# A change to a kernel

A Trainium2 kernel in raw Bass. Each change is traced through the code before it is run; then its result is given, and at the end why.

## The inputs

From the reference program:

~~~python
D_MODEL = 2048
BATCH = 1
SEQ = 256
DEPTH = 1
DEC_BATCH = 8
DEC_SEQ = 4
PAST_LEN = 256
PAGE_SIZE = 128
HEAD_DIM = 128
N_HEADS = D_MODEL // HEAD_DIM
H_A = N_HEADS // 2
H_M = N_HEADS - H_A
W_A = H_A * HEAD_DIM
W_M = H_M * HEAD_DIM
MIX_WIDTH = W_A + W_M
QK_M = 2 * W_M
N_IN = 3 * W_A + H_A + QK_M + 2 * W_M + 2 * H_M
D_FF = 128 * ((8 * D_MODEL // 3 + 127) // 128)
CONV_W = 4
MLSTM_CHUNK = 64
Q_BLOCK = 128
EPS = 1e-6
ATTN_SCALE = HEAD_DIM ** -0.5
kernel_name = 'fox_mlstm_parallel_heads_macaron_step'
~~~

The reference program's inputs, by name, type and shape:

~~~text
x_prompt: float32 [1, 256, 2048]
x_sample: float32 [8, 4, 2048]
cache_k: float32 [1, 20, 128, 8, 128]
cache_v: float32 [1, 20, 128, 8, 128]
cache_logf: float32 [1, 20, 128, 8]
state_conv: float32 [1, 8, 3, 2048]
state_C: float32 [1, 8, 8, 128, 128]
state_n: float32 [1, 8, 8, 128]
state_m: float32 [1, 8, 8]
page_table: int32 [8, 2]
g_ffn1: float32 [1, 2048]
w1_gate: float32 [1, 2048, 5504]
w1_up: float32 [1, 2048, 5504]
w1_down: float32 [1, 5504, 2048]
g_mix: float32 [1, 2048]
w_in: float32 [1, 2048, 7192]
b_fox_f: float32 [1, 8]
b_m_i: float32 [1, 8]
b_m_f: float32 [1, 8]
conv_w: float32 [1, 4, 2048]
conv_b: float32 [1, 2048]
g_q: float32 [1, 128]
g_k: float32 [1, 128]
g_out_a: float32 [1, 8, 128]
g_out_m: float32 [1, 8, 128]
w_out: float32 [1, 2048, 2048]
g_ffn2: float32 [1, 2048]
w2_gate: float32 [1, 2048, 5504]
w2_up: float32 [1, 2048, 5504]
w2_down: float32 [1, 5504, 2048]
~~~

## The kernel

This version passes the check below. Parts that the changes do not touch are left out, as marked.

~~~python
from contextlib import ExitStack
import concourse.bass as bass
from concourse import mybir
from concourse.alu_op_type import AluOpType as ALU
F32 = mybir.dt.float32
F32R = mybir.dt.float32r
I32 = mybir.dt.int32
ACT = mybir.ActivationFunctionType
AX = mybir.AxisListType
P = 128
D = 2048
KD = D // P
TP = 256
# ... lines 14 to 16 left out
T = TP + SM
H = 8
HD = 128
NPG = 2
CHUNK = 23
# ... lines 22 to 37 left out
class Group:
    def __init__(self, turn, index, nk, real, tiles):
        self.turn, self.index, self.real, self.tiles = turn, index, real, tiles
        self.turns = nk // SLOTS
        self.width = P * len(tiles)
def plan():
    turn, index, out = 0, 0, {}
# ... lines 45 to 47 left out
    swiglu = [("gu{}c", 1, KD, KD, gate_up_c), ("gu{}a", 5, KD, KD, gate_up), ("down{}a", 2, 24, CHUNK, plain),
              ("gu{}b", 5, KD, KD, gate_up), ("down{}b", 2, 20, 20, plain)]
    mixer = [("in_a", 4, KD, KD, plain[:6]), ("in_m", 4, KD, KD, plain), ("out", 2, KD, KD, plain)]
    for n, part in ((0, swiglu), (0, mixer), (1, swiglu)):
        for name, count, nk, real, tiles in part:
            out[name.format(n)] = Group(turn, index, nk, real, tiles)
# ... lines 54 to 56 left out
def build(nc, A, O):
# ... lines 58 to 60 left out
    def sem(name):
        if name not in sems:
            sems[name] = ctx.enter_context(nc.semaphore(name))
        return sems[name]
    def area(side):
        scope = ExitStack()
        return scope, lambda name, shape, dt=F32: scope.enter_context(nc.sbuf_tensor(name, shape, dt, side=side))
    def twin(side, alloc, name, shape):
        scope, s_ = area(side)
        with scope:
            rounded = s_(name + "_r", shape, F32R)
        return alloc(name, shape), rounded
    ctx.enter_context(nc.allow_non_contiguous_dma(reason="a few small transposed state vectors"))
    keep, t_ = area("left")
    ctx.enter_context(keep)
    ident, ones = t_("ident", [P, P]), t_("ones", [P, P])
# ... lines 77 to 90 left out
    w_gates = t_("w_gates", [P, KD, 3 * H])
# ... lines 92 to 96 left out
    X = t_("X", [P, KD, T])
    w_raw = t_("w_raw", [P, SLOTS, UW])
    w_hi, w_lo = t_("w_hi", [P, SLOTS, UW], F32R), t_("w_lo", [P, SLOTS, UW], F32R)
    sq, sq_r = twin("left", t_, "sq", [P, 2, T])
    xt = t_("xt", [P, 2, T])
    root, root_r = sq[0:H, :, :], sq_r[0:H, :, :]
    rs, rs_r = twin("left", t_, "rs", [P, 2, T])
    rsx = t_("rsx", [P, T])
    x_sq, x_acc = (sq[:, 0, :], sq[:, 1, :]), xt[:, 1, :]
    sq_ring = [sq[:, 0, :], sq[:, 1, :], xt[:, 0, :], xt[:, 1, :]]
    root_parts = rs_r[0:H, :, :], root_r
    gates_row = rs[0:3 * H, 0, :]
    ps = ctx.enter_context(nc.psum_tensor("ps", [P, NBANK, 512], F32))
    V_FFN, V_MIX, V_CB, V_CW, V_GQ, V_GK, V_GA, V_GM = (0, 32), 16, 48, 64, 128, 129, 130, 138
    scope, l_ = area("left")
    with scope:
        x_rows, vec_rows = l_("x_rows", [P, 3, D]), l_("vec_rows", [P, 2, P])
        g1_rows, lower = l_("g1_rows", [KD, P]), l_("lower", [P, P])
    def operand_memory(name):
        scope, r_ = area("right")
        with scope:
            return r_(name + "_hi", [P, KD, T], F32R), r_(name + "_lo", [P, KD, T], F32R)
    x0 = operand_memory("x0")
    xm_hi, xm_lo = operand_memory("xm")
    y_hi, y_lo = operand_memory("y")
    right_side, r_ = area("right")
    kmn = r_("kmn", [P, 2, H * HD])
    kms = r_("kms", [P, H * HD])
    v_seq = r_("v_seq", [P, H, 2, HD])
    C = r_("C", [P, 2, NB, HD])
    Ws, qw, qn = r_("Ws", [SM, H, SM]), r_("qw", [P, H, 2, SM]), r_("qn", [P, H, SM])
    Wt = r_("Wt", [P, 2, 384])
    Cp = r_("Cp", [P, 2, HD])
    kws, vws = qn, Cp[:, :, :].rearrange("p r (h s) -> p (r h) s", s=SM)
    C_ring = [C[:, 0, :, :], C[:, 1, :, :]] + [w_raw[:, i, :].rearrange("p (b e) -> p b e", b=NB) for i in (2, 3)]
    def swiglu_memory(n):
        scope, l_ = area("left")
        with scope:
# ... lines 135 to 142 stand in the diff
    with scope_mixer:
        ya = m_("ya", [P, H, T])
        scope, l_ = area("left")
        with scope:
# ... lines 147 to 155 stand in the diff
            nl_new = l_("nl_new", [SM, NB * SM])
            scope_p, p_ = area("left")
            with scope_p:
                lt = p_("lt", [P, 3, 3, 2 * H])
                w_gates_hi, w_gates_lo = (p_(n, [P, KD, 3 * H], F32R) for n in ("w_gates_hi", "w_gates_lo"))
            scope_p, p_ = area("left")
            with scope_p:
                Sm, PT = p_("Sm", [P, 2, 384]), p_("PT", [P, 2, 384])
            qz = nl_past
            pz, out_rows = kpT[:, 0, :].rearrange("p (r n) -> p r n", r=4), kpT[:, 1, 0:2 * HD]
            flat = [x[:, :, :].rearrange("p h t -> p (h t)") for x in (qa, ka)]
            v_page = ([kn[:, i, :] for i in range(3)] + [page[:, (NB * NPG + i) % 3, :] for i in range(3)]
                      + [x[:, i * H * HD:(i + 1) * H * HD] for x in flat for i in range(2)])
            VRING = len(v_page)
            PTs, PTn = l_("PTs", [P, 512]), l_("PTn", [SM, 256])
            Ps = l_("Ps", [P, 2, T])
        scope, l_ = area("left")
        with scope:
            ext = l_("ext", [P, 2 * H, EXTW])
            vm, om = l_("vm", [P, H, T]), l_("om", [P, H, T])
            vmn = l_("vmn", [P, 3, H, HD + 1])
            conv_rows = l_("conv_rows", [27, QK])
            conv_last = l_("conv_last", [P, 2 * H, 27])
            r_row, nR_row, m_row, ws_row, em_row = (l_(n, [H, T]) for n in ("r_row", "nR_row", "m_row", "ws_row", "em_row"))
            (b_all, b_all_r), (R_all, R_all_r) = (twin("left", l_, n, [P, T]) for n in ("b_row", "R_row"))
            b_row, R_row = b_all[0:H, :], R_all[0:H, :]
            nR_parts = R_all_r, b_all_r
            counts = l_("counts", [P, TP])
            k_sums = l_("k_sums", [P, H, NB])
            m0 = l_("m0", [H, NB])
            s_rows = l_("s_rows", [H, 3, SM])
            scope_c, c_ = area("left")
            with scope_c:
                conv_acc = c_("conv_acc", [P, 2, EXTW])
            s_all = l_("s_all", [P, H, 3, SM])
            nat = l_("nat", [P, 6, H])
            n_rows = l_("n_rows", [NB * H, 2, HD])
            n0T, n_new = l_("n0T", [P, NB * H]), l_("n_new", [P, 1 + NB, H])
    right_side.close()
    mem.append(swiglu_memory(1))
    scope, l_ = area("left")
    with scope:
        y_rows = l_("y_rows", [P, 3, D])
# ... lines 199 to 205 left out
    def wait_bank(eng, g, turn, gi, b):
        n = len(g.tiles)
# ... lines 208 to 212 left out
    def x_final(eng, i, t):
        if i == 0:
            eng.wait_ge(sem("xT_copied"), t + 1)
# ... lines 216 to 223 left out
    def _(sp):
        def load_turn(turn, slots, parts, fresh=False):
            for s in slots:
# ... lines 227 to 229 left out
                for c, src in parts(s):
                    sp.dma_start(w_raw[:, s, c:c + src.shape[-1]], src).then_inc(w_loaded[s], 32 // len(parts(s)))
        def load_group(g, turn, unit_src, start=0):
# ... lines 233 to 237 left out
        def load_swiglu(n):
# ... lines 239 to 253 left out
            with sp.Fori(0, 5) as i:
                load_group(g, i * g.turns + g.turn, gate_up(i * 512 + CHUNK * P, 512))
            g = groups[f"down{n}b"]
            with sp.Fori(0, 2) as i:
                load_group(g, i * g.turns + g.turn, down(CHUNK, i * UW))
# ... lines 259 to 338 left out
    def _(pool):
        nc.gpsimd.memset(ones[:, :], 1.0).then_inc(pool_const, 1)
        nc.gpsimd.memset(ident[:, :], 0.0).then_inc(pool_const, 1)
        pool.wait_ge(pool_const, 2)
        nc.gpsimd.affine_select(out=upper[:, :], in_=ones[:, :], compare_op=ALU.is_ge, fill=0.0, base=0,
                                pattern=[[1, P]], channel_multiplier=-1)
        nc.gpsimd.affine_select(out=lower[:, :], in_=ones[:, :], compare_op=ALU.is_ge, fill=0.0, base=0,
                                pattern=[[-1, P]], channel_multiplier=1)
        nc.gpsimd.affine_select(out=block4[:, :].rearrange("p (b t) -> p b t", t=TS),
                                in_=ones[0:SM, 0:SM].rearrange("p (b t) -> p b t", t=TS), compare_op=ALU.is_ge,
# ... lines 349 to 356 left out
        nc.gpsimd.affine_select(out=strip[:, :], in_=ones[:, 0:4], compare_op=ALU.is_ge, fill=0.0, base=0,
# ... lines 358 to 375 left out
        for c, name in enumerate(("b_fox_f", "b_m_f", "b_m_i")):
            small(b_gates[:, c * H:(c + 1) * H], A[name].to_broadcast([P, H]))
        small(pages_sb[:, :], A["page_table"].rearrange("b n -> (b n)").unsqueeze(0))
# ... lines 379 to 432 left out
    TILE0 = {f"gu{n}{part}": 43 * n + f for n in (0, 1) for part, f in (("c", 0), ("a", 3), ("b", CHUNK))}
    HID0 = {"c": 0, "a": 3, "b": 0}
    NGRP = {"c": 1, "a": 5, "b": 5}
    EARLY = KD // 2
    @block.scalar
    def _(act):
# ... lines 439 to 446 left out
                    split_hi(turn + kt, s, g.width)
            split_pair(turn + n, 0, after)
        def split_pair(turn, s, width):
            split_hi(turn, s, width)
            split_hi(turn, s + 1, width)
        def split_groups(g, n, after, last=False):
            split_turns(g, g.turn, n * g.turns, after)
            if not last:
                split_pair(g.turn + n * g.turns, 2, after)
        def square(i, src):
            if i >= 4:
                act.wait_ge(sem("sum_done"), i - 3)
            nc.scalar.activation(sq_ring[i % 4], src, ACT.Square).then_inc(sem("sq_ready"), 1)
        def operand_hi(t, dst):
            act.wait_ge(sem("xn_tmp"), t + 1)
            nc.scalar.copy(dst[:, t, :], xt[:, t % 2, :]).then_inc(sem("xn_hi"), 1)
        def x_hi(i, t):
            x_final(act, i, t)
            gain = (V_FFN[0], V_MIX, V_FFN[1])[i] + t
            nc.scalar.activation(X_OP[i][0][:, t, :], X[:, t, :], ACT.Copy,
                                 scale=vecs[:, gain:gain + 1]).then_inc(sem("xn_hi"), 1)
        def x_square(i, t):
            x_final(act, i, t)
            if t >= 3:
                act.wait_ge(sem("x_added"), (KD - 1) * i + t - 2)
            elif i >= 1:
                act.wait_ge(sem("x_added"), (KD - 1) * i)
            nc.scalar.activation(x_acc if t == 0 else x_sq[t % 2], X[:, t, :], ACT.Square).then_inc(sem("x_squared"), 1)
        def sqrt(i, out, src):
            act.wait_ge(sem("mean_ready"), i + 1)
            nc.scalar.activation(out, src, ACT.Sqrt).then_inc(sem("sqrt_ready"), 1)
        def first_group(i, g):
            for kt in range(1, g.turns):
                if i == 0:
# ... lines 481 to 495 stand in the diff
                        x_hi(i, t)
            sqrt((0, 1, 4)[i], rsx[:, :], rs[:, 0, :])
        def last_half(i, g, after):
            turn0 = g.turn + g.turns
            for kt in range(1, g.turns):
                for pair in range(2):
                    split_pair(turn0 + kt, 2 * pair, g.width)
                    j, n = 2 * kt - 2 + pair, 2 * g.turns - 2
                    for t in range(j * EARLY // n, (j + 1) * EARLY // n):
                        x_hi(i, t)
                        x_square(i, t)
            split_pair(turn0 + g.turns, 0, after)
            split_pair(turn0 + g.turns, 2, after)
        def swiglu(n):
            gate = mem[n]["gate"]
            for part in "cab":
                g = groups[f"gu{n}{part}"]
                t0 = TILE0[f"gu{n}{part}"]
                def silus(i):
                    for j in range(len(g.tiles) // 2):
                        act.wait_ge(sem("gate_scaled"), i * 4 + (t0 + j + 1))
                        nc.scalar.activation(gate[:, j, :], gate[:, j, :], ACT.Silu).then_inc(sem("silu_ready"), 1)
                if part == "c":
                    first_group(2 * n, g)
                    split_pair(g.turn + g.turns, 0, UW)
                    silus(0)
                    split_pair(g.turn + g.turns, 2, UW)
                    continue
                with act.Fori(0, NGRP[part]) as i:
                    turn0 = i * g.turns + g.turn
                    split_turns(g, turn0, g.turns, UW)
                    silus(i)
                    split_pair(turn0 + g.turns, 2, UW)
                if part == "a":
# ... lines 530 to 543 left out
        nc.scalar.activation(rsx[:, 0:1], ones[:, 0:1], ACT.Copy)
# ... lines 545 to 561 left out
        for i in range(1, 4):
            turn0 = g.turn + i * g.turns
            for kt in range(g.turns):
# ... lines 565 to 590 left out
                if i == 3 and kt == 0:
                    sqrt(2, root, rs[0:H, :, :])
# ... lines 593 to 691 left out
        sqrt(3, root, rs[0:H, :, :])
        for t in range(KD):
# ... lines 694 to 704 left out
    def _(dve):
        chain = [0]
        def link(ins):
            chain[0] += 1
            ins.then_inc(sem("dve_chain"), 1)
            dve.wait_ge(sem("dve_chain"), chain[0])
        def split_lo(turn, slot, width):
            dve.wait_ge(w_hi_ready, turn * SLOTS + (slot + 1))
            nc.vector.tensor_tensor(w_lo[:, slot, 0:width], w_raw[:, slot, 0:width], w_hi[:, slot, 0:width].bitcast(F32),
                                    ALU.subtract).then_inc(w_lo_ready, 1)
        def split_turns(g, turn, n, after):
            with dve.Fori(1, n) as kt:
                for s in range(SLOTS):
                    split_lo(turn + kt, s, g.width)
            split_pair(turn + n, 0, after)
        def split_pair(turn, s, width):
            split_lo(turn, s, width)
            split_lo(turn, s + 1, width)
        def rsqrt_mean(i, y, v, tmp, src, width):
            nc.vector.tensor_scalar(v, src, 1.0 / width, EPS, ALU.mult, ALU.add).then_inc(sem("mean_ready"), 1)
            dve.wait_ge(sem("sqrt_ready"), i + 1)
            link(nc.vector.reciprocal(y, y))
            link(nc.vector.tensor_tensor(tmp, y, y, ALU.mult))
            link(nc.vector.scalar_tensor_tensor(tmp, v, -0.5, tmp, ALU.mult, ALU.mult))
            return nc.vector.scalar_tensor_tensor(y, tmp, 1.5, y, ALU.add, ALU.mult)
        def head_norm(j, x, gain):
            dve.wait_ge(sem("spread_done"), j + 1)
            bank = j % 2 + (6 if j < 2 * H else 1)
            return lambda out: nc.vector.scalar_tensor_tensor(out, x, gain, ps[:, bank, 0:T], ALU.mult, ALU.mult)
        def parts(x, hi, lo):
            link(nc.vector.tensor_copy(hi, x))
            return nc.vector.tensor_tensor(lo, x, hi.bitcast(F32), ALU.subtract)
        def operand_lo(t, dst_hi, dst_lo):
            dve.wait_ge(sem("xn_hi"), 32 + t + 1)
            nc.vector.tensor_tensor(dst_lo[:, t, :], xt[:, t % 2, :], dst_hi[:, t, :].bitcast(F32),
                                    ALU.subtract).then_inc(sem("xn_ready"), 1)
        def x_lo(i, t):
            dve.wait_ge(sem("xn_hi"), (0, 16, 48)[i] + t + 1)
            gain = (V_FFN[0], V_MIX, V_FFN[1])[i] + t
# ... lines 744 to 753 stand in the diff
                dve.wait_ge(sem("x_added"), (KD - 1) * i + t - 1)
            if t >= 1:
# ... lines 756 to 772 stand in the diff
                    for t in range(4 * kt + 4, 4 * kt + 8):
                        x_lo(i, t)
                if i >= 1 and kt < 3:
                    for t in range(EARLY + 4 * kt - 4, EARLY + 4 * kt):
                        x_lo(i, t)
            if i == 0:
                dve.wait_ge(sem("vecT_done"), 1)
                link(nc.vector.tensor_copy(vecs[:, KD:146], ps[:, 6, KD:146]))
                nc.vector.tensor_copy(seq_half[:, :], ps[:, 6, 160:162])
                dve.wait_ge(pool_const, 6)
                nc.vector.tensor_tensor(seq_rows[:, :].rearrange("p (g j t) -> p g j t", g=2, j=4),
                                        ps[:, 6, 192:224].rearrange("p (g j t) -> p g j t", g=2, j=4),
                                        strip[:, :].unsqueeze(1).unsqueeze(3).to_broadcast([P, 2, 4, TS]), ALU.mult)
                nc.vector.tensor_scalar(gq_scaled[:, :], vecs[:, V_GQ:V_GQ + 1], SCALE, None, ALU.mult)
            dve.wait_ge(sem("x_summed"), i + 1)
            link(rsqrt_mean((0, 1, 4)[i], rsx[:, :], rs[:, 0, :], xt[:, 0, :], ps[:, 7, 0:T], D))
        def last_half(i, g, scale, after):
            turn0 = g.turn + g.turns
            for kt in range(1, g.turns):
                for pair in range(2):
                    split_pair(turn0 + kt, 2 * pair, g.width)
                    j, n = 2 * kt - 2 + pair, 2 * g.turns - 2
                    for t in range(j * EARLY // n, (j + 1) * EARLY // n):
                        x_lo(i, t)
                        x_add(i, t)
            split_pair(turn0 + g.turns, 0, after)
            residual(g, 1, scale)
            split_pair(turn0 + g.turns, 2, after)
        def first_half(g, scale):
            split_turns(g, g.turn, g.turns, UW)
            residual(g, 0, scale)
            split_pair(g.turn + g.turns, 2, UW)
        def swiglu(n):
            hid_hi, hid_lo = mem[n]["hid"]
            gate, up = mem[n]["gate"], mem[n]["up"]
            for part in "cab":
                g = groups[f"gu{n}{part}"]
                t0, f0, nj = TILE0[f"gu{n}{part}"], HID0[part], len(g.tiles) // 2
# ... lines 811 to 819 left out
                def hidden(i):
# ... lines 821 to 825 left out
                    for j in range(nj):
                        dve.wait_ge(sem("hid_made"), i * 4 + (t0 + j + 1))
                        nc.vector.tensor_scalar(hid_hi[:, i * 4 + (f0 + j), :], up[:, j, :], 1.0, None,
                                                ALU.mult).then_inc(sem("hid_hi_ready"), 1)
                    for j in range(nj):
                        dve.wait_ge(sem("hid_hi_ready"), i * 4 + (t0 + j + 1))
                        nc.vector.tensor_tensor(hid_lo[:, i * 4 + (f0 + j), :], up[:, j, :],
                                                hid_hi[:, i * 4 + (f0 + j), :].bitcast(F32),
# ... lines 834 to 854 left out
            d = groups[f"down{n}b"]
            first_half(d, 0.5)
            if n == 0:
                last_half(1, d, 0.5, groups["in_a"].width)
            else:
                split_turns(d, d.turn + d.turns, d.turns, UW)
                residual(d, 1, 0.5)
        def residual(g, half, scale):
            for b in range(NBANK):
                wait_bank(dve, g, half * g.turns + g.turn, half + g.index, b)
                x = X[:, half * NBANK + b, :]
                nc.vector.scalar_tensor_tensor(x, ps[:, b, 0:T], scale, x, ALU.mult, ALU.add).then_inc(banks_free, 1)
        nc.vector.memset(neg_ones[:, :], -1.0)
        nc.vector.memset(mask_q[:, P:2 * P], 0.0)
        nc.vector.memset(G[:, :, :], 0.0)
        dve.wait_ge(pool_const, 4)
        nc.vector.tensor_scalar(neg_upper[:, :], upper[:, :], -1.0, None, ALU.mult)
        for c in (0, 2 * P):
            nc.vector.tensor_scalar(mask_q[:, c:c + P], lower[:, :], -1.0, BIG, ALU.add, ALU.mult)
        nc.vector.tensor_scalar(tri_r[:, :], upper[:, :], -1.0, BIG, ALU.add, ALU.mult)
        nc.vector.tensor_copy(ident_r[:, :], ident[:, :])
        nc.vector.tensor_tensor(head_rows[:, :], ident[:, 0:H], ident[:, SM:SM + H], ALU.add)
        nc.vector.tensor_tensor(upper4[:, :], upper[0:SM, 0:SM], block4[:, :], ALU.mult)
        link(nc.vector.tensor_tensor(lower4[:, :], lower[0:SM, 0:SM], block4[:, :], ALU.mult))
        nc.vector.tensor_scalar(neg_upper4[:, :], upper4[:, :], -1.0, None, ALU.mult)
        nc.vector.tensor_scalar(mask4_q[:, :], lower4[:, :], -1.0, BIG, ALU.add, ALU.mult)
        nc.vector.tensor_scalar(mask4_t[:, :], upper4[:, :], -1.0, BIG, ALU.add, ALU.mult)
        nc.vector.tensor_copy(spread[:, :].rearrange("p (j s) -> p j s", j=4),
                              ident[0:SM, 0:SM].unsqueeze(1).to_broadcast([SM, 4, SM]))
        link(nc.vector.memset(one_hot[:, :, :], 0.0))
        for h in range(H):
            nc.vector.memset(one_hot[:, h, h:h + 1], 1.0)
        nc.vector.tensor_copy(sel[:, :, :], ident[:, 0:H].unsqueeze(2).to_broadcast([P, H, P])).then_inc(banks_free, NBANK)
        g = groups["gu0c"]
# ... lines 889 to 902 stand in the diff
        nc.vector.tensor_tensor(w_gates_lo[:, :, :], w_gates[:, :, :], w_gates_hi[:, :, :].bitcast(F32),
                                ALU.subtract).then_inc(sem("w_gates_split"), 1)
        g = groups["in_a"]
        split_pair(g.turn + g.turns, 0, g.width)
        e, a, z, gf = lt[:, 1, :, :], lt[:, 0, :, :], lt[:, 2, :, :], G[:, :, 0:2 * H]
        def gates_to_rows():
            dve.wait_ge(sem("gates_done"), 1)
            nc.vector.tensor_tensor(gates_row[:, :], ps[0:3 * H, 6, 0:T], rsx[0:3 * H, :], ALU.mult).then_inc(
                sem("gates_row_ready"), 1)
        def gates_biased():
            dve.wait_ge(sem("gates_t_done"), 1)
            nc.vector.tensor_tensor(G[:, 0:2, :], ps[:, 7, 0:48].rearrange("p (t g) -> p t g", t=2),
                                    b_gates[:, :].unsqueeze(1).to_broadcast([P, 2, 3 * H]), ALU.add)
            link(nc.vector.tensor_tensor(G[0:SM, 2, :], ps[0:SM, 7, 48:72], b_gates[0:SM, :], ALU.add))
            nc.vector.scalar_tensor_tensor(a, gf, -1.0, gf, ALU.mult, ALU.max).then_inc(sem("abs_ready"), 1)
        def log1p_begin():
            dve.wait_ge(sem("abs_exp"), 1)
            link(nc.vector.tensor_scalar(a, e, 2.0, None, ALU.add))
            link(nc.vector.reciprocal(a, a))
            link(nc.vector.tensor_tensor(e, e, a, ALU.mult))
            link(nc.vector.tensor_tensor(z, e, e, ALU.mult))
            link(nc.vector.tensor_scalar(a, z, 1.0 / 17, None, ALU.mult))
        def log1p_end():
            for c in range(15, 1, -2):
                link(nc.vector.scalar_tensor_tensor(a, a, 1.0 / c, z, ALU.add, ALU.mult))
            link(nc.vector.scalar_tensor_tensor(e, a, 1.0, e, ALU.add, ALU.mult))
            link(nc.vector.tensor_scalar(z, gf, 0.0, None, ALU.min))
            nc.vector.scalar_tensor_tensor(LF[:, :, :], e, -2.0, z, ALU.mult, ALU.add).then_inc(sem("lf_ready"), 1)
# ... lines 931 to 945 stand in the diff
                dst, j = (qa, ka, ya)[(6 * i + b) // H], (6 * i + b) % H
# ... lines 947 to 952 stand in the diff
            for kt in range(g.turns):
                if kt >= 1:
                    split_pair(turn0 + kt, 2, g.width)
                if i == 1 and kt == 1:
                    gates_to_rows()
                if i == 1 and kt == 3:
                    log1p_end()
                if i == 3 and kt == 2:
                    k_norm(6)
                    k_norm(7)
                    for h in range(4):
                        q_norm(h)
                if i == 3 and kt == 3:
                    for h in range(4, H):
                        q_norm(h)
                    c_out()
                split_pair(turn0 + kt + 1, 0, g.width if (i, kt) != (3, g.turns - 1) else UW)
                if i == 1 and kt == 1:
                    gates_biased()
                if i == 1 and kt == 2:
                    log1p_begin()
                if i == 3 and kt == 0:
                    head_roots()
                if i == 3 and kt == 1:
                    for h in range(6):
                        k_norm(h)
            in_a_out(i)
            split_pair(turn0 + g.turns, 2, g.width if i < 3 else UW)
        def s_mask(h):
            dve.wait_ge(sem("s_done"), h + 1)
            b = h % 2
            if h >= 2:
                dve.wait_ge(sem("pt_done"), h - 1)
            for q, c0, c1 in ((0, 0, P), (1, P, 384)):
                link(nc.vector.tensor_tensor(Sm[:, b, c0:c1], ps[:, b, c0:c1], mask_q[:, c0:c1], ALU.add))
                link(nc.vector.tensor_reduce(mx[:, b, q:q + 1], Sm[:, b, c0:c1], AX.X, ALU.max))
# ... lines 989 to 1004 left out
        def queries_apart(b):
            if b >= 2:
                dve.wait_ge(sem("sT_done"), NPG * (b - 1))
            nc.vector.tensor_tensor(
                qz[:, b % 2, :].rearrange("p (h g q) -> p h g q", h=H, g=NB),
                qa[:, :, TP:T].rearrange("p h (g q) -> p h g q", g=NB),
                one_hot[:, b, 0:NB].unsqueeze(1).unsqueeze(3).to_broadcast([P, H, NB, TS]), ALU.mult).then_inc(sem("qz_ready"), 1)
# ... lines 1012 to 1025 left out
        nc.vector.tensor_scalar(nl_new[:, :].rearrange("p (h s) -> p h s", h=H),
                                LF[0:SM, 2, 0:H].unsqueeze(2).to_broadcast([SM, H, SM]), -1.0, None, ALU.mult)
        dve.wait_ge(sem("lf_past_loaded"), 16 * NB * NPG)
        dve.wait_ge(sem("sT_done"), NB * NPG)
        for c in range(NPG):
            last = nc.vector.tensor_scalar(
                nl_past[:, c, :].rearrange("p (h b q) -> p h b q", b=NB, h=H),
                lf_past[:, :, :].rearrange("p (b c) h -> p h b c", c=NPG)[:, :, :, c].unsqueeze(3)
                .to_broadcast([P, H, NB, TS]), -1.0, None, ALU.mult)
        last.then_inc(sem("nl_ready"), 1)
        dve.wait_ge(sem("sample_logits"), 1)
        nc.vector.tensor_reduce(mx[:, 0, :], ps[:, 6, :].rearrange("p (g s) -> p g s", g=2), AX.X, ALU.max)
        link(nc.vector.tensor_reduce(mx[:, 1, :], ps[:, 5, 0:2 * SM].rearrange("p (g s) -> p g s", g=2), AX.X, ALU.max))
# ... lines 1039 to 1047 left out
        for p in range(NB * NPG):
# ... lines 1049 to 1051 left out
            nc.vector.tensor_tensor(
                pz[:, p % 4, :].rearrange("p (h b q) -> p h b q", h=H, b=NB),
                PTs[:, c * 256:(c + 1) * 256].rearrange("p (h b q) -> p h b q", h=H, b=NB),
                one_hot[:, b, 0:NB].unsqueeze(1).unsqueeze(3).to_broadcast([P, H, NB, TS]), ALU.mult).then_inc(sem("pz_ready"), 1)
# ... lines 1056 to 1075 left out
        nc.vector.tensor_tensor(ws_row[:, TP:T].rearrange("h (b t) -> h b t", t=TS), r_s,
                                R_s[:, :, TS - 1].unsqueeze(2).to_broadcast([H, NB, TS]),
                                ALU.subtract).then_inc(sem("rows_sum"), 1)
        nc.vector.tensor_tensor(s_rows[:, 0, :].rearrange("h (b t) -> h b t", t=TS),
                                m0[:, :].unsqueeze(2).to_broadcast([H, NB, TS]), R_s,
# ... lines 1081 to 1083 left out
        ins = nc.vector.tensor_copy(s_rows[:, 2, :], ws_row[:, TP:T])
        ins.then_inc(sem("s_rows_ready"), 1)
        dve.wait_ge(sem("s_rows_ready"), 1)
        parts(nR_row[:, :], *(x[0:H, :] for x in nR_parts))
# ... lines 1088 to 1155 left out
        for i in range(4):
            t, half = i // 2, i % 2
            dve.wait_ge(sem("kT_done"), 6 + i + 1)
            nc.vector.tensor_tensor(
                kmn[:, t, half * 512:(half + 1) * 512].rearrange("p (h d) -> p h d", h=4),
                ps[:, i, :].rearrange("p (h d) -> p h d", h=4),
                nat[:, 3 + t, 4 * half:4 * half + 4].unsqueeze(2).to_broadcast([P, 4, HD]), ALU.mult).then_inc(sem("kw_ready"), 1)
        for i in range(2):
            dve.wait_ge(sem("vsT_done"), i + 1)
            nc.vector.tensor_tensor(
                v_seq[:, 4 * i:4 * i + 4, :, :],
                ps[:, 7 - i, :].rearrange("p (h e) -> p h e", h=4).unsqueeze(2).to_broadcast([P, 4, 2, HD]),
                seq_half[:, :].unsqueeze(1).unsqueeze(3).to_broadcast([P, 4, 2, HD]), ALU.mult).then_inc(sem("v_seq_ready"), 1)
# ... lines 1169 to 1176 left out
        link(nc.vector.tensor_tensor(Ws[:, :, :], s_all[0:SM, :, 1, :], mask4_t[:, :].unsqueeze(1).to_broadcast([SM, H, SM]), ALU.add))
        nc.vector.tensor_tensor(Ws[:, :, :], Ws[:, :, :], nat[0:SM, 2, :].unsqueeze(2).to_broadcast([SM, H, SM]),
                                ALU.add).then_inc(sem("ws_logits"), 1)
        weights(0)
        nc.vector.tensor_reduce(k_sums[:, :, :], kws[:, :, :].rearrange("p h (x t) -> p h x t", t=TS), AX.X, ALU.add)
# ... lines 1182 to 1188 left out
        for i in range(2):
            ins = nc.vector.tensor_tensor(
                qn[:, :, halves[i]].rearrange("p h (b t) -> p h b t", t=TS),
                qw[:, :, i, halves[i]].rearrange("p h (b t) -> p h b t", t=TS),
                n0T[:, 32 * i:32 * (i + 1)].rearrange("p (b h) -> p h b", h=H).unsqueeze(3).to_broadcast([P, H, 4, TS]),
# ... lines 1194 to 1242 left out
        link(rsqrt_mean(3, root, rs[0:H, :, :], xt[0:H, :, :], xt[0:H, :, :], HD))
        link(nc.vector.tensor_tensor(root[:, 1, :], root[:, 1, :], ws_row[:, :], ALU.mult))
        parts(root, *root_parts).then_inc(sem("root_ready"), 1)
        for j in range(KD + 1):
            if j < KD:
# ... lines 1248 to 1267 left out
    def _(pe):
        mm, tr = nc.tensor.matmul, nc.tensor.transpose
        def keep_busy(bank, n):
            for _ in range(n):
                mm(ps[:, bank, 0:P], ones[:, :], ones[:, :], start=True, stop=True)
        def turn_products(g, turn0, gi, kt, x_hi, x_lo, first, last, x_ready, between=None):
            for pair in range(2):
# ... lines 1275 to 1277 left out
                for b, c in enumerate(g.tiles):
# ... lines 1279 to 1281 left out
                    for s in slots:
                        hi, lo, k = w_hi[:, s, c:c + P], w_lo[:, s, c:c + P], kt * SLOTS + s
                        mm(out, hi, x_hi[:, k, :], start=first and pair == 0 and s == slots[0], stop=False)
                        mm(out, hi, x_lo[:, k, :], start=False, stop=False)
                        ins = mm(out, lo, x_hi[:, k, :], start=False, stop=last and pair == 1 and s == slots[-1])
                    if b == len(g.tiles) - 1:
                        ins.then_inc(w_used, 1)
                    elif last and pair == 1:
                        ins.then_inc(bank_done, 1 if b < len(g.tiles) - 2 else NBANK + 1 - len(g.tiles))
                    if between:
                        between(2 * kt + pair, b)
        def group_products(g, i, x_hi, x_lo, x_ready):
            turn0, gi = i * g.turns + g.turn, i + g.index
            turn_products(g, turn0, gi, 0, x_hi, x_lo, True, False, x_ready)
            with pe.Fori(1, g.turns - 1) as kt:
                turn_products(g, turn0, gi, kt, x_hi, x_lo, False, False, x_ready)
            turn_products(g, turn0, gi, g.turns - 1, x_hi, x_lo, False, True, x_ready)
        def x_transpose(t):
            pe.wait_ge(sem(f"x_loaded{t // 8}"), 48)
            if t >= 6:
                pe.wait_ge(sem("xT_copied"), t - 1)
# ... lines 1303 to 1306 left out
            ins.then_inc(sem("xT_done"), 1)
# ... lines 1308 to 1310 left out
        def first_group(i, g, x_hi, x_lo, x_ready):
            between = rest_of_x if i == 0 else None
            turn_products(g, g.turn, g.index, 0, x_hi, x_lo, True, False, x_ready, between)
            if i == 0:
                turn_products(g, g.turn, g.index, 1, x_hi, x_lo, False, False, x_ready, between)
            with pe.Fori(2 if i == 0 else 1, g.turns - 1) as kt:
                turn_products(g, g.turn, g.index, kt, x_hi, x_lo, False, False, x_ready)
            if i == 0:
                pe.wait_ge(small_loaded, 16 * 16)
                pe.wait_ge(sem("xT_copied"), KD)
# ... lines 1321 to 1325 left out
            pe.wait_ge(sem("x_added"), (KD - 1) * (i + 1))
            mm(ps[:, 7, 0:T], ones[:, :], x_acc, start=True, stop=True).then_inc(sem("x_summed"), 1)
            turn_products(g, g.turn, g.index, g.turns - 1, x_hi, x_lo, False, True, x_ready)
        def groups_products(g, count, x_hi, x_lo, x_ready):
            if count == 1:
                group_products(g, 0, x_hi, x_lo, x_ready)
            else:
                with pe.Fori(0, count) as i:
                    group_products(g, i, x_hi, x_lo, x_ready)
        def sums(i, bank, stop_start):
            pe.wait_ge(sem("sq_ready"), i + 1)
            mm(ps[:, bank, 0:T], ones[:, :], sq_ring[i % 4], start=stop_start[0],
               stop=stop_start[1]).then_inc(sem("sum_done"), 1)
        def spread_row(out, h, parts, start=True, stop=True):
            n = parts[0].shape[0]
            mm(out, sel[0:n, h, :], parts[0], start=start, stop=False)
            return mm(out, sel[0:n, h, :], parts[1], start=False, stop=stop)
# ... lines 1343 to 1347 left out
        def head_spread(bank, used, used0, n):
            pe.wait_ge(sem("root_ready"), n + 1)
            for j in range(2 * H):
                if j >= 2:
                    pe.wait_ge(sem(used), used0 + j - 1)
                spread_row(ps[:, bank + j % 2, 0:T], j % H, [x[:, j // H, :] for x in root_parts]).then_inc(
                    sem("spread_done"), 1)
        def swiglu(n):
            x, hid = mem[n]["x"], mem[n]["hid"]
            xr, hr = (sem("xn_ready"), 48 * n), sem("hid_ready")
            first_group(2 * n, groups[f"gu{n}c"], *x, xr)
            groups_products(groups[f"gu{n}a"], 5, *x, xr)
            groups_products(groups[f"down{n}a"], 2, *hid, (hr, 43 * n))
            groups_products(groups[f"gu{n}b"], 5, *x, xr)
            groups_products(groups[f"down{n}b"], 2, *hid, (hr, 43 * n + CHUNK))
        pe.wait_ge(pool_const, 1)
        keep_busy(7, 7)
        pe.wait_ge(pool_const, 4)
        pe.wait_ge(sem("g1_loaded"), 16)
        tr(ps[:, 0, 0:KD], g1_rows[:, :], ident[0:KD, 0:KD]).then_inc(sem("g1T_done"), 1)
        keep_busy(7, 18)
        for t in range(4):
            x_transpose(t)
        keep_busy(7, 12)
        swiglu(0)
        g = groups["in_a"]
        xr = (sem("xn_ready"), 16)
        first_group(1, g, xm_hi, xm_lo, xr)
        lf = lambda t, kind, n=P: LF[0:n, t, kind * H:(kind + 1) * H]
        def gates():
            pe.wait_ge(sem("w_gates_split"), 1)
            for k in range(KD):
                out = ps[0:3 * H, 6, 0:T]
                mm(out, w_gates_hi[:, k, :], xm_hi[:, k, :], start=k == 0, stop=False)
                mm(out, w_gates_hi[:, k, :], xm_lo[:, k, :], start=False, stop=False)
                ins = mm(out, w_gates_lo[:, k, :], xm_hi[:, k, :], start=False, stop=k == KD - 1)
            ins.then_inc(sem("gates_done"), 1)
        def gates_to_columns():
            pe.wait_ge(sem("gates_row_ready"), 1)
            for t, n in TT:
                ins = tr(ps[0:n, 7, t * 3 * H:(t + 1) * 3 * H], gates_row[:, t * P:t * P + n], ident[0:3 * H, 0:3 * H])
            ins.then_inc(sem("gates_t_done"), 1)
        def k_spread(h):
            if h == 0:
# ... lines 1392 to 1403 stand in the diff
                pe.wait_ge(sem("qk_normed"), H + 3 + i)
            else:
                pe.wait_ge(sem("kn_ready"), i - 1)
            for j in range(4):
                ins = tr(ps[0:n, 6 + i % 2, j * P:(j + 1) * P], ka[:, 4 * half + j, t * P:t * P + n], ident[:, :])
            ins.then_inc(sem("kT_done"), 1)
        def c_sums():
            pe.wait_ge(sem("qk_normed"), 2 * H - 1)
            mm(ps[0:H, 6, 0:P], lf(0, 0), neg_upper[:, :], start=True, stop=True)
            mm(ps[0:H, 6, P:TP], lf(0, 0), neg_ones[:, :], start=True, stop=False)
            mm(ps[0:H, 6, P:TP], lf(1, 0), neg_upper[:, :], start=False, stop=True).then_inc(sem("c_done"), 1)
        def beside_g1(step, b):
            if step == 1 and b == 5:
                gates()
            if step == 2 and b == 5:
                gates_to_columns()
            if step >= 5 and b == 5:
                head_sums(SUM_QK, 6, range(2 * step - 10, 2 * step - 8))
        def beside_g2(step, b):
            if step == 0 and b == 5:
                pe.wait_ge(sem("lf_ready"), 1)
            if 2 <= step <= 4 and b == 5:
                head_sums(SUM_QK, 6, range(2 * step + 2, 2 * step + 4))
        def beside_g3(step, b):
            if step == 0 and b == 5:
                head_sums(SUM_QK, 6, range(12, 2 * H))
            if step == 3:
                k_spread(b)
            if step == 4 and b < 2:
                k_spread(6 + b)
            if step == 4 and b >= 2:
                q_spread(b - 2)
            if step == 5:
                k_natural(b)
# ... lines 1438 to 1453 left out
        pe.wait_ge(sem("neg_c_ready"), 1)
        natural(lambda h, c, n: ya[:, h, c:c + n], 2, "vT_done")
        pe.wait_ge(sem("vn_ready"), 6)
        def scores(h):
            if h >= 2:
                pe.wait_ge(sem("s_masked"), h - 1)
            for q, c0, c1 in ((0, 0, P), (1, P, 384)):
                out, n = ps[:, h % 2, c0:c1], c1 - c0
                mm(out, qa[:, h, q * P:(q + 1) * P], ka[:, h, 0:n], start=True, stop=False)
                ins = spread_row(out, h, [x[:, 0:n] for x in neg_c_parts], start=False)
# ... lines 1464 to 1517 left out
        add = dict(start=False, stop=True, skip_group_check=True)
        for g2 in range(2):
# ... lines 1520 to 1522 left out
            mm(o1, nl_past[:, 0, r], ones[:, :], **add)
            mm(o1, nl_past[:, 1, r], upper[:, :], **add)
        for g2 in range(2):
            r = slice(g2 * P, (g2 + 1) * P)
            o2 = ps[:, 5, g2 * SM:(g2 + 1) * SM]
            mm(o2, nl_past[:, 0, r], ones[:, 0:SM], **add)
            mm(o2, nl_past[:, 1, r], ones[:, 0:SM], **add)
# ... lines 1530 to 1556 left out
        for bank, up, one, up4 in ((3, neg_upper, neg_ones, neg_upper4), (4, upper, ones, upper4)):
# ... lines 1558 to 1610 left out
        def scores(h):
# ... lines 1612 to 1620 left out
            spread_row(ps[:, 1, 0:TP], h, [x[:, 0:TP] for x in nR_parts], stop=False)
            mm(ps[:, 1, 0:P], ident_r[:, :], tri_r[:, :], start=False, stop=True)
            spread_row(ps[:, 1, TP:384], h, [x[:, P:TP] for x in nR_parts], stop=False)
# ... lines 1624 to 1640 left out
        add = dict(start=False, skip_group_check=True)
# ... lines 1642 to 1702 left out
        pe.wait_ge(sem("xn_tmp"), KD)
# ... lines 1704 to 1707 left out
        for i in range(12):
# ... lines 1709 to 1711 left out
            for j in range(4):
                ins = tr(ps[0:n, i % 4, j * P:(j + 1) * P], X[:, (i % 4) * 4 + j, t * P:t * P + n], ident[:, :])
# ... lines 1714 to 1736 left out
~~~

## The check

Each version is built for the chip and then run in the instruction-level simulator with its race detector on. The run must end, and the outputs must be finite and agree with the reference within bounds. A version can fail by a data race, a semaphore race, a deadlock, NaN or inf, wrong values, a read of memory that it has not written, or a refusal by the build. The simulator fills memory that was never written with NaN and refuses most reads of bytes that still belong to an earlier tile.

## Change 1, to the kernel above

~~~diff
--- before.py
+++ after.py
@@ -135,8 +135,10 @@
             if n == 1:
                 l_("x1_offset", [P, 16])
             x = x0 if n == 0 else (l_("x1_hi", [P, KD, T], F32R), l_("x1_lo", [P, KD, T], F32R))
-            l_(f"hid_offset{n}", [P, 8 if n == 0 else 8])
-            return dict(x=x, hid=(l_(f"hid_hi{n}", [P, CHUNK, T], F32R), l_(f"hid_lo{n}", [P, CHUNK, T], F32R)),
+            l_(f"hid_offset{n}", [P, 16 if n == 0 else 8])
+            hid_hi = l_(f"hid_hi{n}", [P, CHUNK, T], F32R)
+            l_(f"hid_apart{n}", [P, 32])
+            return dict(x=x, hid=(hid_hi, l_(f"hid_lo{n}", [P, CHUNK, T], F32R)),
                         gate=l_(f"gate{n}", [P, 4, T]), up=l_(f"up{n}", [P, 4, T]))
     mem = [swiglu_memory(0)]
     scope_mixer, m_ = area("left")
@@ -147,9 +149,12 @@
             qa, ka = l_("qa", [P, H, T]), l_("ka", [P, H, T])
             kn, vn = l_("kn", [P, 3, H * HD]), l_("vn", [P, 3, H * HD])
             mx, nmx, den, rden = (l_(n, [P, 2, 2]) for n in ("mx", "nmx", "den", "rden"))
-            neg_c, neg_c_r = twin("left", l_, "neg_c", [H, TP])
-            neg_c_parts = rs_r[0:H, 1, 0:TP], neg_c_r[:, :]
+            neg_c, neg_c_r = twin("left", l_, "neg_c", [P, TP])
+            neg_c_parts = l_("neg_hi", [P, TP], F32R), neg_c_r
             page = l_("page", [P, 3, H * HD])
+            scope_r, s_ = area("left")
+            with scope_r:
+                qk_parts = s_("root_hi", [P, 2, T], F32R), s_("root_lo", [P, 2, T], F32R)
             kpT = l_("kpT", [P, 2, H * HD])
             lf_past = l_("lf_past", [P, NB * NPG, H])
             nl_past = l_("nl_past", [P, NPG, NB * SM])
@@ -481,15 +486,15 @@
                     for t in range(4 * kt, 4 * kt + 4):
                         x_hi(i, t)
                 split_pair(g.turn + kt, 0, g.width)
-                if i == 0 and kt < 3:
-                    for t in range(8 * kt - 8, 8 * kt - 4):
+                if i == 0 and kt == 2:
+                    for t in range(8, 12):
                         x_square(i, t)
                 if i >= 1 and kt < 3:
                     for t in range(EARLY + 4 * kt - 4, EARLY + 4 * kt):
                         x_square(i, t)
                 split_pair(g.turn + kt, 2, g.width)
                 if i == 0 and kt < 3:
-                    for t in range(8 * kt - 4, 8 * kt):
+                    for t in range(0 if kt == 1 else 12, 8 * kt):
                         x_square(i, t)
                 if i >= 1 and kt < 3:
                     for t in range(EARLY + 4 * kt - 4, EARLY + 4 * kt):
@@ -744,10 +749,9 @@
             hi, lo = X_OP[i]
             nc.vector.scalar_tensor_tensor(lo[:, t, :], X[:, t, :], vecs[:, gain:gain + 1], hi[:, t, :].bitcast(F32),
                                            ALU.mult, ALU.subtract).then_inc(sem("xn_ready"), 1)
-        def x_copies(tiles):
-            for t in tiles:
-                dve.wait_ge(sem("xT_done"), t + 1)
-                nc.vector.tensor_copy(X[:, t, :], ps[:, 1 + t if t < 4 else 6 + t % 2, 0:T]).then_inc(sem("xT_copied"), 1)
+        def x_copy(t):
+            dve.wait_ge(sem("xT_done"), t + 1)
+            nc.vector.tensor_copy(X[:, t, :], ps[:, 1 + t if t < 4 else 6 + t % 2, 0:T]).then_inc(sem("xT_copied"), 1)
         def x_add(i, t):
             dve.wait_ge(sem("x_squared"), KD * i + t + 1)
             if t >= 2:
@@ -756,17 +760,28 @@
                 nc.vector.tensor_tensor(x_acc, x_acc, x_sq[t % 2], ALU.add).then_inc(sem("x_added"), 1)
         def first_group(i, g):
             if i == 0:
-                x_copies(range(8, 12))
-                for t in range(4, 8):
-                    x_lo(i, t)
+                x_copy(8)
+                x_lo(0, 4)
+                x_lo(0, 5)
+                for t in range(2):
+                    x_copy(9 + t)
+                    split_lo(g.turn + 1, t, g.width)
+                x_copy(11)
+                x_lo(0, 6)
+                x_lo(0, 7)
+                for t in range(2):
+                    x_copy(12 + t)
+                    split_lo(g.turn + 1, 2 + t, g.width)
+                x_copy(14)
+                x_copy(15)
             for kt in range(1, g.turns):
-                split_pair(g.turn + kt, 0, g.width)
-                if i == 0 and kt == 1:
-                    x_copies(range(12, KD))
+                if i >= 1 or kt >= 2:
+                    split_pair(g.turn + kt, 0, g.width)
                 if kt < 3:
                     for t in range(8 * kt - 8, 8 * kt - 4) if i == 0 else range(EARLY + 4 * kt - 4, EARLY + 4 * kt):
                         x_add(i, t)
-                split_pair(g.turn + kt, 2, g.width)
+                if i >= 1 or kt >= 2:
+                    split_pair(g.turn + kt, 2, g.width)
                 if i == 0 and kt < 3:
                     for t in range(8 * kt - 4, 8 * kt):
                         x_add(i, t)
@@ -889,14 +904,19 @@
         dve.wait_ge(sem("g1T_done"), 1)
         nc.vector.tensor_copy(vecs[:, 0:KD], ps[:, 0, 0:KD]).then_inc(sem("g1_ready"), 1)
         dve.wait_ge(sem("g1_ready"), 1)
-        x_copies(range(0, 4))
+        for t in range(4):
+            x_copy(t)
         x_lo(0, 0)
         x_lo(0, 1)
         split_pair(0, 0, g.width)
-        x_copies(range(4, 8))
+        x_copy(4)
         x_lo(0, 2)
+        x_copy(5)
         x_lo(0, 3)
-        split_pair(0, 2, g.width)
+        x_copy(6)
+        split_lo(0, 2, g.width)
+        x_copy(7)
+        split_lo(0, 3, g.width)
         swiglu(0)
         first_group(1, groups["in_a"])
         link(nc.vector.tensor_copy(w_gates_hi[:, :, :], w_gates[:, :, :]))
@@ -931,15 +951,15 @@
         def head_roots():
             dve.wait_ge(sem("sum_done"), SUM_QK + 2 * H)
             link(rsqrt_mean(2, root, rs[0:H, :, :], xt[0:H, :, :], ps[0:H, 6:8, 0:T], HD))
-            parts(root, *root_parts).then_inc(sem("root_ready"), 1)
+            parts(root, *(x[0:H, :, :] for x in qk_parts)).then_inc(sem("root_ready"), 1)
         def k_norm(h):
             head_norm(h, ka[:, h, :], vecs[:, V_GK:V_GK + 1])(ka[:, h, :]).then_inc(sem("qk_normed"), 1)
         def q_norm(h):
             head_norm(H + h, qa[:, h, :], gq_scaled[:, :])(qa[:, h, :]).then_inc(sem("qk_normed"), 1)
         def c_out():
             dve.wait_ge(sem("c_done"), 1)
-            link(nc.vector.tensor_copy(neg_c[:, :], ps[0:H, 6, 0:TP]))
-            parts(neg_c[:, :], *neg_c_parts).then_inc(sem("neg_c_ready"), 1)
+            link(nc.vector.tensor_copy(neg_c[0:H, :], ps[0:H, 6, 0:TP]))
+            parts(neg_c[0:H, :], *(x[0:H, :] for x in neg_c_parts)).then_inc(sem("neg_c_ready"), 1)
         def in_a_out(i):
             for b in range(6):
                 wait_bank(dve, g, g.turn + i * g.turns, g.index + i, b)
@@ -947,6 +967,11 @@
                 nc.vector.tensor_tensor(dst[:, j, :], ps[:, b, 0:T], rsx[:, :], ALU.mult).then_inc(
                     banks_free, 1 if b < 5 else 3)
         in_a_out(0)
+        for x in qk_parts:
+            nc.vector.tensor_scalar(x[:, :, :], ones[:, 0:1].unsqueeze(2).to_broadcast([P, 2, T]), 0.0, None, ALU.mult)
+        for x in neg_c_parts:
+            ins = nc.vector.tensor_scalar(x[:, :], ones[:, 0:1].to_broadcast([P, TP]), 0.0, None, ALU.mult)
+        link(ins)
         split_pair(g.turn + g.turns, 2, g.width)
         for i in range(1, 4):
             turn0 = g.turn + i * g.turns
@@ -1392,12 +1417,12 @@
                 pe.wait_ge(sem("root_ready"), 1)
             if h >= 2:
                 pe.wait_ge(sem("qk_normed"), h - 1)
-            spread_row(ps[:, 6 + h % 2, 0:T], h, [x[:, 1, :] for x in root_parts]).then_inc(sem("spread_done"), 1)
+            spread_row(ps[:, 6 + h % 2, 0:T], h, [x[:, 1, :] for x in qk_parts]).then_inc(sem("spread_done"), 1)
         def q_spread(h):
             pe.wait_ge(sem("qk_normed"), H + h - 1)
             if 4 <= h < 6:
                 pe.wait_ge(sem("kn_ready"), h + 1)
-            spread_row(ps[:, 6 + h % 2, 0:T], h, [x[:, 0, :] for x in root_parts]).then_inc(sem("spread_done"), 1)
+            spread_row(ps[:, 6 + h % 2, 0:T], h, [x[:, 0, :] for x in qk_parts]).then_inc(sem("spread_done"), 1)
         def k_natural(i):
             (t, n), half = TT[i // 2], i % 2
             if i < 2:
~~~

### Trace

1. The diff, hunk by hunk.
- Hunk 1: `hid_offset0` goes from 8 to 16 floats; a 32-float pad `hid_apart{n}` is put between `hid_hi` and `hid_lo`. Later left-side addresses shift.
- Hunk 2: `neg_c` grows from [8, 256] to [128, 256]; `neg_c_parts[0]` becomes a new F32R tensor `neg_hi`; `qk_parts` (`root_hi`, `root_lo`, [128, 2, T], F32R) is allocated in a scope that closes at once, so `kpT` starts at the same address.
- Hunk 3: ScalarE `first_group`, i = 0: squares 0..3 move behind the second `split_pair` of kt = 1 (`x_squared`, `x_added`).
- Hunk 4: `x_copies` becomes `x_copy(t)`, same banks and semaphores.
- Hunk 5: VectorE `first_group(0)` interleaves `x_copy(8..15)`, `x_lo(4..7)` and the four `split_lo` of turn 1.
- Hunk 6: the prologue interleaves `x_copy(4..7)` with `x_lo(2,3)` and `split_lo(0, 2..3)`.
- Hunk 7: `head_roots` writes `qk_parts[0:H]`; `c_out` writes `neg_c[0:H]` and the parts.
- Hunk 8: zero fills of all four parts after `in_a_out(0)`, closed by one `link`.
- Hunk 9: `k_spread` and `q_spread` read `qk_parts` on 128 partitions.

2. Space. Fewer partitions reserve the same bytes per partition, so `neg_c` costs nothing more. `neg_hi` adds 256 × 4 = 1024 B to the mixer scope. With SM = 32, T = 288: `qk_parts` is 2 × 2304 = 4608 B and lies inside `kpT` (2 × 1024 × 4 = 8192 B). The pads add 160 B for n = 0 and 128 B for n = 1. The total cannot be formed from the printed lines.

3. ScalarE square counts. kt = 1 issues t = 0..7 after the second pair; kt = 2 issues 8..11, then `range(12, 16)`. The sequence stays 0..15, so `x_squared` and the wait `x_added >= t - 2` keep their meaning.

4. Does the new VectorE order close a cycle? Order: copies 0..3, lo 0, lo 1, split(0,0), split(0,1), copy 4, lo 2, copy 5, lo 3, copy 6, split(0,2), copy 7, split(0,3), copy 8, lo 4, lo 5, copy 9, split(1,0), copy 10, split(1,1), copy 11, lo 6, lo 7, copy 12, split(1,2), copy 13, split(1,3), copy 14, copy 15. `rest_of_x` (lines 1308 to 1310) is left out, as is the ScalarE prologue. The passing order had copies 4..7 after split(0,0..1), 8..11 after split(0,2..3), 12..15 after split(1,0..1). Each copy in the new order still stands after the split pair that it followed before: copy 4 after split(0,1), copy 8 after split(0,3), copy 12 after split(1,1). The tiles each product pair needs also come first: lo 2, 3 before copy 8; lo 4, 5 before copy 9; lo 6, 7 before copy 12, which is where they stood before.

5. The instructions that moved earlier are `x_lo` and `split_lo`, which wait on ScalarE. `x_lo(0,4)` needs `x_hi(0,4)`, which needs `xT_copied >= 5`, already given. split(1,0) needs `split_hi` of turn 1, behind `x_hi(0,7)` (`xT_copied >= 8`, given by copy 7) and behind the reuse of slots 0, 1 by TensorE pair 0 of turn 0. That pair's transposes up to t = 7 wait `xT_copied >= t - 1 = 6`, given by copy 5. split(1,2) needs pair 1 of turn 0 done, whose transposes up to 11 need 10 copies; copy 9 precedes it. split(0,2) comes after copy 6 and needs only ScalarE's prologue split. No cycle forms on these lines.

6. Squares against adds, kt = 1. ScalarE `x_square(0,3)` waits `x_added >= 1`, which needs `x_add(0,1)`; VectorE reaches it after copy 15, with all four splits of turn 1 done. Those need `split_hi` slots 0..3, now all ahead of the squares on ScalarE. Copy 15 needs transposes only. At kt = 2: split(2,0) follows `x_hi(8..11)`, adds 8..11 follow squares 8..11, then split(2,2), adds 12..15. `w_lo_ready` still counts four per turn in slot order 0..3. The counts hold.

7. Banks 6, 7 for copies: `x_transpose` keeps `xT_copied >= t - 1`, so transpose 8 (bank 6) starts after copy 6 has finished. The order of copies is unchanged, so this guard stands.

8. Legality of the fills. `tensor_scalar` on VectorE, SBUF source `ones` broadcast with step 0, F32R SBUF output; the passing code already writes F32R `hid_hi` by `tensor_scalar`, and the value is 1.0 × 0.0 = 0. `ones` was written by GpSimd and VectorE waited `pool_const >= 4`. `spread_row` now has n = 128: `sel[0:128, h, :]` is written over all P partitions from `ident[:, 0:H]`, one-hot on row h. Rows 8..127 of the parts are zero after the fills, so no NaN enters.

9. Do the fills overwrite swiglu 0 memory still in use? The mixer scope aliases `hid0`, `gate0`, `up0`. The fills follow `in_a_out(0)`, whose `wait_bank` implies that TensorE finished group 0 of `in_a`, after `down0b`; the Trainium skill, "TensorE: Matmul & The Clock Gate", states that matmuls complete in program order. `gate0` and `up0` were finished before `hid_ready`, earlier still. The wait on the banks covers these writes.

10. Fill followed by the real writes on the same engine. Only the last fill (`neg_c_r`) carries `link`; VectorE then waits for its completion. The Trainium skill, "PSUM — Partial Sum Buffer", gives the VectorE queue as strict FIFO; it does not state completion order, but `head_roots` and `c_out` come two groups later, after many linked completions of later VectorE instructions. `neg_c_r` is the twin of `neg_c`: `c_out` overwrites rows 0..7 only, rows 8..127 stay zero. TensorE reads after `root_ready >= 1` and `neg_c_ready >= 1`, both raised later than the link.

11. `qk_parts` against `kpT`. The bytes must stay untouched from `in_a_out(0)` to the last `q_spread`. The writers of `kpT` (and `pz`, `out_rows`) are in left-out lines; the printed `pz` write stands in the sample attention, after `c_out`. The last spread is covered by `q_norm(7)`'s wait on `spread_done >= 16`, and `c_out` follows it. `page` ends before `root_hi`, so page loads do not reach it. Nothing printed writes `kpT` early.

12. Shifted aliases. `neg_hi` pushes `page`, `kpT`, `lf_past` and later tensors up by 1024 B, and hunk 1 moves `hid_lo0` by 160 B, so mixer tensors meet other swiglu bytes. When the early DMAs into `page` and `lf_past` are issued is left out. `root_parts` is still written by the later `parts(root, *root_parts)` before `head_spread` waits `root_ready >= n + 1`.

13. Weighing. The reordering keeps every count and forms no cycle; the new operands are legal and written in full before their first read. The riskiest new accesses are the zero fills, of `neg_c_parts` over swiglu memory and of `qk_parts` under `kpT`, closed by `wait_bank` in `in_a_out(0)` and by `link(ins)`. Space and shifted aliases remain unverified. The version is expected to pass.

Verdict before the run: it passes the check (chance of passing: 66 in 100).

### Result

The version passed the check.

## Why change 1 passed

A near version deadlocked:

~~~text
DeadlockException: Deadlock detected!
simulate(): machine quiescent with 41 timeline(s) still parked — deadlock:
  core 0 I-1875: parked on SemWait { wait: SyncWait { sync_type: semaphore, id: 108, ant_name: Some("banks_free"), wait_mode: sem_ge_imm, wait_value: Some(128), wait_reg: None }, receive_overhead_ns: 8 }
  core 0 I-2221: parked on SemWait { wait: SyncWait { sync_type: semaphore, id: 163, ant_name: Some("x_added"), wait_mode: sem_ge_imm, wait_value: Some(1), wait_reg: None }, receive_overhead_ns: 8 }
[cut]
~~~

From that version to this one:

~~~diff
--- before.py
+++ after.py
@@ -487,6 +487,6 @@
                         x_hi(i, t)
                 split_pair(g.turn + kt, 0, g.width)
-                if i == 0 and kt < 3:
-                    for t in range(8 * kt - 8, 8 * kt - 4):
+                if i == 0 and kt == 2:
+                    for t in range(8, 12):
                         x_square(i, t)
                 if i >= 1 and kt < 3:
@@ -495,5 +495,5 @@
                 split_pair(g.turn + kt, 2, g.width)
                 if i == 0 and kt < 3:
-                    for t in range(8 * kt - 4, 8 * kt):
+                    for t in range(0 if kt == 1 else 12, 8 * kt):
                         x_square(i, t)
                 if i >= 1 and kt < 3:
~~~

The weakest place is VectorE's new `first_group(0)`. It now issues `split_lo(g.turn + 1, 2 + t, g.width)` before the `kt` loop, ahead of every `x_add`. `split_lo` waits on `w_hi_ready`, which ScalarE raises in `split_pair(g.turn + kt, 2, g.width)`.

The rule comes from the code: an engine parked on a wait issues nothing behind it, so no ScalarE wait on `x_added` may stand ahead of that pair at kt = 1.

The near version kept squares 0..3 between the two pairs. `x_square(0, 3)` waits `x_added >= 1` (15 × 0 + 3 − 2), the value of I-2221 in the message, and it is the only printed wait that can park at that value (the one in `x_add(0, 2)` stands behind its own increment). The first increment comes from `x_add(0, 1)`, behind the `split_lo` of slot 2, which needs a `split_hi` behind the parked square. The `banks_free` wait is likely downstream.

This version closes it with `if i == 0 and kt == 2` and `range(0 if kt == 1 else 12, 8 * kt)`: squares 0..7 follow both pairs. The original kernel had the near version's ScalarE lines and was safe because VectorE issued `x_add` 0..3 between its two pairs, as it still does with adds 8..11 at kt = 2. The cycle consists of semaphore waits, so it would likely hang a chip too (not run).

The trace in hindsight. Step 6 decided it: it found the wait `x_added >= 1` in `x_square(0,3)` and that all four `split_hi` of turn 1 now precede the squares on ScalarE, the order the near version lacked. One clause of step 4 is false: "which is where they stood before" holds for lo 2, 3 and lo 6, 7, but lo 4, 5 stood behind copy 11 in the original order, not before copy 9.

Step 7 took the bank of each transpose from `x_copy`, as the lines that write it are left out. Steps 4 and 5 assumed when the left-out `rest_of_x` issues transposes; step 5's bounds of 6 and 10 copies rest on that guess. Steps 9, 11 and 12 rested on left-out lines (`wait_bank`'s body, the writers of `kpT`, the early DMAs). The pass settles space at build and, in the simulator, the shifted aliases and `kpT` over `qk_parts`. The completion order behind the single `link(ins)` in step 10 is not run on a chip.

To carry over. When a raw Bass change moves one engine's waiting instructions (here `split_lo`) ahead of its increments (here `x_added`), walk the partner engine's stream up to the awaited increment and check that no wait whose count needs one of the postponed increments stands before it.
